# A change to a kernel

A Trainium2 kernel in raw Bass. Each change is traced through the code before it is run; then its result is given, and at the end why.

## The inputs

From the reference program:

~~~python
D_MODEL = 1024
BATCH = 1
SEQ = 256
DEPTH = 1
DEC_BATCH = 8
DEC_SEQ = 4
PAST_LEN = 2048
PAGE_SIZE = 128
ML_H = 4
ML_DK = 128
ML_DV = 128
ML_W = ML_H * ML_DV
MLSTM_CHUNK = 64
GD_H = 4
GD_DK = 128
GD_DV = 128
GD_W = GD_H * GD_DV
GD_CONV_CH = 2 * GD_H * GD_DK + GD_W
CONV_W = 4
GDN_CHUNK = 64
XA_H = 4
XA_DH = 128
XA_W = XA_H * XA_DH
MEM_LEN = 256
N_GROUPS = 4
EXPERTS_PER_GROUP = 4
N_EXPERTS = N_GROUPS * EXPERTS_PER_GROUP
TOP_K_IN_GROUP = 2
D_EXPERT = 512
EPS = 1e-6
IN_SIZES = (ML_H * ML_DK, ML_H * ML_DK, ML_W, ML_H, ML_H, ML_W,
            GD_CONV_CH, GD_H, GD_H, GD_W,
            XA_W,
            D_MODEL, D_MODEL, D_MODEL)
N_IN = sum(IN_SIZES)
kernel_name = 'hybrid_mlstm_gdn_memxattn_hmoe_step'
~~~

The reference program's inputs, by name, type and shape:

~~~text
x_prompt: float32 [1, 256, 1024]
x_sample: float32 [8, 4, 1024]
mem_prompt: float32 [1, 256, 1024]
cache_mem_k: float32 [1, 8, 256, 4, 128]
cache_mem_v: float32 [1, 8, 256, 4, 128]
state_mlstm_C: float32 [1, 8, 4, 128, 128]
state_mlstm_n: float32 [1, 8, 4, 128]
state_mlstm_m: float32 [1, 8, 4]
state_gdn_S: float32 [1, 8, 4, 128, 128]
state_gdn_conv: float32 [1, 8, 3, 1536]
norm_mix: float32 [1, 1024]
w_in: float32 [1, 1024, 7696]
b_igate: float32 [1, 4]
b_fgate: float32 [1, 4]
mlstm_norm: float32 [1, 512]
conv_w: float32 [1, 4, 1536]
a_log: float32 [1, 4]
dt_bias: float32 [1, 4]
gdn_norm: float32 [1, 128]
mem_norm: float32 [1, 1024]
w_mem_kv: float32 [1, 1024, 1024]
w_br_mlstm: float32 [1, 512, 1024]
w_br_gdn: float32 [1, 512, 1024]
w_br_xattn: float32 [1, 512, 1024]
w_out: float32 [1, 1024, 1024]
norm_ffn: float32 [1, 1024]
w_router_group: float32 [1, 1024, 4]
b_router_group: float32 [1, 4]
w_router_expert: float32 [1, 1024, 16]
b_router_expert: float32 [1, 16]
w_exp_gate: float32 [1, 16, 1024, 512]
w_exp_up: float32 [1, 16, 1024, 512]
w_exp_down: float32 [1, 16, 512, 1024]
final_norm: float32 [1024]
~~~

## The kernel

This version passes the check below. Parts that the changes do not touch are left out, as marked.

~~~python
from contextlib import ExitStack
import numpy as np
import concourse.bass as bass
from concourse import mybir
F32 = mybir.dt.float32
I32 = mybir.dt.int32
ALU = mybir.AluOpType
ACT = mybir.ActivationFunctionType
AX = mybir.AxisListType
D = 1024
KD = D // 128
SEQ, NB, DS = 256, 8, 4
NS = NB * DS
T = SEQ + NS
TILES = [(0, 128), (128, 128), (SEQ, NS)]
H, DH = 4, 128
W = H * DH
DA = DH + 1
L = 64
NCH = SEQ // L + NB
# ... lines 21 to 46 left out
C_ID, C_NEGP, C_NEGS, C_LVL = 0, 128, 256, 288
# ... lines 48 to 59 left out
def constants():
# ... lines 61 to 63 left out
    t[:, C_NEGP:C_NEGP + 128] = np.where((s // L == l // L) & (s <= l), 0, NEG)
# ... lines 65 to 76 left out
    t[:, C_RST:C_RST + T] = np.where(n < SEQ, n % L != 0, n % DS != 0)
# ... lines 78 to 81 left out
def build(nc, a, out):
# ... lines 83 to 95 left out
    PS = ctx.enter_context(nc.psum_tensor("PS", [128, 8, 512], F32))
    ident = cst[:, C_ID:C_ID + 128]
    at = [0]
# ... lines 99 to 145 left out
    def bank_of(name):
        return PS[:, uses[name][0], :]
    def freed(name):
        return free[uses[name][0]]
# ... lines 150 to 159 left out
    S = {}
# ... lines 161 to 215 left out
    kT, p = spare(p, 128, W)
# ... lines 217 to 249 left out
    raw, p = place(A0, 128, 3, W)
    kb, p = place(p, 128, W)
    kbg, p = place(p, 128, W)
# ... lines 253 to 255 left out
    Ak = [dG, gtmp]
    AT, p = place(p, 128, W)
    Tm, p = place(p, 128, W)
    Um, p = place(p, 128, W)
    Xm, p = place(p, 128, W)
# ... lines 261 to 409 left out
        before = UNIT_SLOT.count(s_)
# ... lines 411 to 450 left out
    PART_AT = [{"raw": "GG", "forms": "B", "KK": "GG", "X0": "B", "X1": "G", "X2": "G", "X3": "B", "X4": "G", "X5": "G",
                "wT": "B", "vn0": "GG", "vn1": "BGGB", "hb": "GGGG"},
               {"raw": "B", "forms": "G", "KK": "G", "X0": "B", "X1": "G", "X2": "G", "X3": "B", "X4": "B", "X5": "G",
                "wT": "G", "vn0": "BGG", "vn1": "BGGB", "hb": "GGGG"},
               {"raw": "B", "forms": "G", "KK": "G", "X0": "B", "X1": "GG", "wT": "B", "vn": "GG", "hb": "GGGG"}]
# ... lines 456 to 470 left out
    def _(pe):
# ... lines 472 to 477 left out
        def turn_rows(j, banks):
            n = NS if j == 2 else 128
            for hf, b in enumerate(banks):
                o = use(("xT", j, hf), b)
                for c in range(4):
                    ins = pe.transpose(o[:, c * n:(c + 1) * n],
                                       xin[0:n, j, 512 * hf + 128 * c:512 * hf + 128 * c + 128],
                                       ident[0:n, 0:n])
# ... lines 486 to 491 left out
        pe.transpose(o[:, 0:NV], vrow, ident[0:NV, 0:NV]).then_inc(full[6], 1)
# ... lines 493 to 529 left out
        for hf in range(2):
            o = use(("KT", hf), 4 + hf)
            for h in range(2):
                for m in range(2):
                    ins = pe.transpose(o[:, 256 * h + 128 * m:256 * h + 128 * m + 128],
                                       memk[:, m, 128 * (2 * hf + h):128 * (2 * hf + h) + 128], ident)
# ... lines 536 to 539 left out
        for c in range(NCT):
            ins = pe.transpose(o[:, c * nr:(c + 1) * nr], crow[:, 128 * c:128 * c + 128], ident[0:nr, 0:nr])
# ... lines 542 to 554 left out
        for j, (name, b) in enumerate((("cols", 7), ("dec", 6))):
            o = use(name, b)
            for t, (t0, n) in enumerate(TILES):
                ins = pe.transpose(o[0:n, 128 * t:128 * t + 128], STK[j][:, t0:t0 + n], ident)
# ... lines 559 to 564 left out
        def masked_rows(name, b, row, t):
# ... lines 566 to 568 left out
            pe.matmul(o[0:n, 0:H * n].rearrange("p (h l) -> p h l", h=H), ident[0:n, 0:n],
# ... lines 570 to 574 left out
        def turn(name, b, src, n):
            o = use(name, b)
            for h in range(H):
                ins = pe.transpose(o[:, h * n:(h + 1) * n], src[:, 128 * h:128 * h + 128], ident[0:n, 0:n])
# ... lines 579 to 593 left out
        def first_forms(t):
# ... lines 595 to 598 left out
            turn(("kT", t), 1, k_t[0:n, t, :], n)
# ... lines 600 to 624 left out
        def turn_keys(b):
            pe.wait_ge(sg(f"Kb{b % 4}"), 16 * (b // 4 + 1))
            for g in range(2):
                bk = 5 * g
                o = use(("KbT", b, g), bk)
                for h in (2 * g, 2 * g + 1):
                    for m in range(2):
                        ins = pe.transpose(o[:, MEM * (h % 2) + 128 * m:MEM * (h % 2) + 128 * m + 128],
                                           Kb[b % 4][:, m, 128 * h:128 * h + 128], ident)
# ... lines 634 to 646 left out
        def turn_probabilities(t):
            pe.wait_ge(sg("pr"), t + 1)
            for m in range(2):
                bk = 1 + m + 2 * t
                o = use(("prT", t, m), bk)
                for h in range(H):
                    ins = pe.transpose(o[:, 128 * h:128 * h + 128], pr[:, h, 128 * m:128 * m + 128], ident)
# ... lines 654 to 664 left out
        for t, (t0, n) in enumerate(TILES):
# ... lines 666 to 670 left out
            pe.wait_ge(*taken(("kT", t)))
# ... lines 672 to 690 left out
            if t < 2:
                for c in range(2):
                    r = slice(L * c, L * c + L)
# ... lines 694 to 699 left out
                    for h in range(H):
                        ins = pe.matmul(oo[h // 2][r, (h % 2) * DA:(h % 2 + 1) * DA],
                                        qwx[:, h * n + L * c:h * n + L * c + L], Cp[:, h, :],
# ... lines 703 to 758 left out
        pe.transpose(o[0:NB * H + H, 0:128], nst, ident).then_inc(full[3], 1)
# ... lines 760 to 776 left out
        for g in range(3):
            b = (0, 5, 0)[g]
            o = use(("tail", g), b)
            for c in range(4):
                ins = pe.transpose(o[0:HIST * (NB + 1), 128 * c:128 * c + 128], tailT[:, 4 * g + c, :], ident)
            ins.then_inc(full[b], 1)
        def turn_sample_probabilities():
            pe.wait_ge(sg("pr"), 3)
            o = use("spT", 4)
            for m in range(2):
                ins = pe.transpose(o[:, 128 * m:128 * m + 128], pr[:, 0, 128 * m:128 * m + 128], ident)
            ins.then_inc(full[4], 1)
        def read_caches():
            pe.wait_ge(*taken("spT"))
            o = use("hcs", 4)
            for b in range(NB):
                v = Vb[b] if b < 4 else Kb[b - 4]
                pe.wait_ge(*((sg(f"Vb{b}"), 16) if b < 4 else (sg(f"Kb{b - 4}"), 48)))
                for m in range(2):
                    for h in range(H):
                        ins = pe.matmul(o[NS * h:NS * h + NS, 0:128],
                                        spT[:, m, 128 * b + NS * h:128 * b + NS * h + NS],
                                        v[:, m, 128 * h:128 * h + 128],
                                        start=(b == 0 and m == 0), stop=(b == NB - 1 and m == 1))
            ins.then_inc(full[4], 1)
        def turn_samples():
            pe.wait_ge(*taken("hcs"))
            o = use("hcsT", 4)
            pe.transpose(o[:, 0:128], hcs, ident).then_inc(full[4], 1)
        def gate_half(j, c, half):
            if half == 0:
                merges[0] += 1
                if c % 4 == 0:
                    pe.wait_ge(*unit_ready(("gate", j, c // 4)))
                use(("mg", j, c), 5 + merges[0] % 2)
            b = uses[("mg", j, c)][0]
            w = unit(("gate", j, c // 4))
            for k in range(4 * half, 4 * half + 4):
                ins = pe.matmul(PS[:, b, 0:T], w[:, 512 * k + 128 * (c % 4):512 * k + 128 * (c % 4) + 128], hT[:, k, :],
                                start=(k == 0), stop=(k == KD - 1))
            if half:
                ins.then_inc(full[b], 1)
                unit_last[("gate", j, c // 4)] = ("mg", j, c)
        def branch(j, c, b=7):
            if c == 0:
                pe.wait_ge(*unit_ready(("br", j)))
            o = use(("mb", j, c), b)
            for k in range(H):
                ins = pe.matmul(o[:, 0:T], unit(("br", j))[:, D * k + 128 * c:D * k + 128 * c + 128], brT[j][:, k, :],
                                start=(k == 0), stop=(k == H - 1))
            ins.then_inc(full[b], 1)
            unit_last[("br", j)] = ("mb", j, c)
        def part(which):
            n = parts_done[which]
            parts_done[which] += 1
            if which == "G" and n < 2 * len(GATES):
                gate_half(*GATES[n // 2], n % 2)
            if which == "B" and n < len(BRANCHES):
                assert parts_done["G"] >= 2 * n + 2
                branch(*BRANCHES[n])
        def part_at(t, point):
            for which in PART_AT[t][point]:
                part(which)
        parts_done, merges = {"G": 0, "B": 0}, [0]
        turn_sample_probabilities()
        pe.wait_ge(sg("rowG"), 1)
        pe.wait_ge(sg("cvT"), 3)
        def turn_raw(t):
            t0, n = TILES[t]
            for g in range(3):
                b = (2, 3, 0)[g]
                o = use(("raw", t, g), b)
                for c in range(4):
                    ins = pe.transpose(o[0:n, 128 * c:128 * c + 128], cvT[:, 4 * g + c, t0:t0 + n], ident)
                ins.then_inc(full[b], 1)
            masked_rows(("dG", t), 1, rowG, t)
        def states_out(h):
            pe.wait_ge(sg("vnb"), h + 1)
            for g in range(2):
                o = use(("So2", h, g), g)
# ... lines 857 to 862 stand in the diff
        turn_raw(0)
        read_caches()
        for t, (t0, n) in enumerate(TILES):
            part_at(t, "raw")
            if t == 0:
                turn_samples()
            pe.wait_ge(sg("gq"), 4 * t + 1)
            turn(("kT2", t), 4, raw[0:n, 1, :], n)
            pe.wait_ge(sg("gq"), 4 * t + 2)
            turn(("kbT", t), 2, kb[0:n, :], n)
            pe.wait_ge(sg("gq"), 4 * t + 3)
            turn(("qT2", t), 3, raw[0:n, 0, :], n)
            pe.wait_ge(sg("gq"), 4 * t + 4)
            turn(("qdT", t), 0, qd[0:n, :], n)
            part_at(t, "forms")
            pe.wait_ge(*taken(("kT2", t)))
            pe.wait_ge(*taken(("kbT", t)))
# ... lines 880 to 888 stand in the diff
            part_at(t, "KK")
            nl = 2 if t == 2 else LEVELS
            for k in range(nl):
                pe.wait_ge(sg("ATk"), lv(t, k) + 1)
# ... lines 893 to 901 stand in the diff
                if k == 0:
                    continue
                pe.wait_ge(*taken(("X", t, k)))
                if k > 1:
# ... lines 906 to 926 stand in the diff
            if t < 2:
                for c in range(2):
                    r = slice(L * c, L * c + L)
                    o = use(("vn", t, c), 4)
# ... lines 931 to 937 stand in the diff
                        pe.wait_ge(*taken(("So", t, c - 1) if c else ("So", t - 1, 1)))
                    else:
                        pe.wait_ge(sg("S0"), 1)
                    for h in range(H):
                        hc = slice(h * n + L * c, h * n + L * c + L)
                        hv = slice(128 * h, 128 * h + 128)
                        ins = pe.matmul(o[r, hv], kbT[:, hc], Sp[:, hv], start=False, stop=(h == H - 1),
                                        skip_group_check=True)
                    ins.then_inc(full[4], 1)
                    part_at(t, f"vn{c}")
                    pe.wait_ge(*taken(("vn", t, c)))
                    o = use(("So", t, c), 0)
                    for h in range(H):
                        hv = slice(128 * h, 128 * h + 128)
                        ins = pe.matmul(o[:, hv], kd[r, hv], vn[r, hv], start=True, stop=True)
                    ins.then_inc(full[0], 1)
                    o = use(("go", t, c), 1)
                    for h in range(H):
                        hc = slice(h * n + L * c, h * n + L * c + L)
                        hv = slice(128 * h, 128 * h + 128)
                        pe.matmul(o[r, hv], qdT[:, hc], Sp[:, hv], start=(h == 0), stop=False,
                                  skip_group_check=True)
                        ins = pe.matmul(o[r, hv], QKT[r, hc], vn[r, hv], start=False, stop=(h == H - 1),
                                        skip_group_check=True)
                    ins.then_inc(full[1], 1)
                turn_raw(t + 1)
                part_at(t, "hb")
            else:
                hc = [slice(h * n, (h + 1) * n) for h in range(H)]
                hv = [slice(128 * h, 128 * h + 128) for h in range(H)]
                hp = [slice(NS * h, NS * h + NS) for h in range(H)]
                for h in range(H):
                    pe.wait_ge(sg(f"Ss_in{h}"), 16)
                pe.wait_ge(sg("qdm"), 1)
                o = use("go2", 1)
                for b in range(NB):
                    for h in range(H):
                        pe.matmul(o[hp[h], 0:DH], qdm[:, h, b, :], Ss[h][:, b, :], start=(b == 0), stop=False,
                                  skip_group_check=True)
                o2 = use("vn2", 4)
                for h in range(H):
                    pe.matmul(o2[hp[h], 0:DH], Um[0:n, hc[h]], raw[0:n, 2, hv[h]], start=True, stop=False,
                              skip_group_check=True)
                pe.wait_ge(sg("nwm"), 1)
                for b in range(NB):
                    for h in range(H):
                        ins = pe.matmul(o2[hp[h], 0:DH], nwm[:, h, b, :], Ss[h][:, b, :], start=False,
                                        stop=(b == NB - 1), skip_group_check=True)
                ins.then_inc(full[4], 1)
                part_at(t, "vn")
                pe.wait_ge(*taken("vn2"))
                for h in range(H):
                    ins = pe.matmul(o[hp[h], 0:DH], QKT[0:n, hc[h]], vns[:, hv[h]], start=False, stop=True,
                                    skip_group_check=True)
                ins.then_inc(full[1], 1)
                part_at(t, "hb")
        for which in rest_of(parts_done):
            part(which)
        turn_out(2)
        for c in (6, 7):
            for half in range(2):
                gate_half(1, c, half)
        states_out(0)
        pe.wait_ge(*taken(("hbT", 2)))
        for c in range(KD):
            branch(1, c, (7, 5, 6)[c % 3])
            if c in STATE_AT:
                states_out(STATE_AT[c])
        def project_out(t, nn):
            b = 2 + OUT_ORDER.index((t, nn)) % 4
            if (t, nn) != OUT_ORDER[0]:
                project(("out", nn), mixT, (t,), (b,))
                return
            pe.wait_ge(*unit_ready(("out", nn)))
            o = use((("out", nn), t), b)
            for k in range(KD):
                pe.wait_ge(sg("mixed"), k + 1)
                ins = pe.matmul(o, mixT[:, k, 128 * t:128 * t + 128], unit(("out", nn))[:, 512 * k:512 * k + 512],
                                start=(k == 0), stop=(k == KD - 1))
            ins.then_inc(full[b], 1)
        def turn_x2(t, hf):
# ... lines 1019 to 1021 left out
            for c in range(4):
                ins = pe.transpose(o[:, c * n:(c + 1) * n], x2[0:n, t, 512 * hf + 128 * c:512 * hf + 128 * c + 128],
                                   ident[0:n, 0:n])
# ... lines 1025 to 1033 left out
        def keep_busy(n):
            pe.wait_ge(free[3], count[3])
            for _ in range(n):
                pe.matmul(PS[:, 3, :], ident, cst[:, 0:512], start=True, stop=True)
# ... lines 1038 to 1081 left out
        def turn_slots(pr_, p, g):
# ... lines 1083 to 1087 left out
            for hf in range(2):
                pe.wait_ge(*gtaken("xT", 2 * pr_ + hf, p, g))
                o = gbank("xT", 2 * pr_ + hf)
                for c in range(4):
                    ins = pe.transpose(o[:, 128 * c:128 * c + 128],
                                       xg[pr_][:, 512 * hf + 128 * c:512 * hf + 128 * c + 128], ident)
# ... lines 1094 to 1132 left out
        def turn_weights(p):
            pe.wait_ge(sg("last_w"), p + 1)
            for pr_ in range(2):
                pe.wait_ge(*ltaken("pT", pr_, p))
                o = lbank("pT", pr_)
                for t, (t0, n) in enumerate(TILES):
                    ins = pe.transpose(o[:, t0:t0 + n], last_w[t][0:n, 128 * pr_:128 * pr_ + 128], ident[0:n, 0:n])
# ... lines 1140 to 1162 left out
        def turn_act(e, p, g):
# ... lines 1164 to 1166 left out
            for c in range(2):
                ins = pe.transpose(o[:, 128 * c:128 * c + 128], actb[:, e % 2, 128 * c:128 * c + 128], ident)
# ... lines 1169 to 1197 left out
    def _(sp):
# ... lines 1199 to 1201 left out
        sp.dma_start(ident, a["table"][:, C_ID:C_ID + 128]).then_inc(sg("id_in"), 16)
# ... lines 1203 to 1298 left out
    def _(pool):
# ... lines 1300 to 1375 left out
        for h in range(H):
            if h == 2:
                pool.wait_ge(*filled(("raw", 2, 2)))
# ... lines 1379 to 1393 left out
        def waited(p):
            if not isinstance(p, int):
                pool.wait_ge(sg("tick"), POOL_TICKS * (p - 1) + (ticks[0] + 1))
                pool.tensor_tensor(tick, ident[0:1, 0:1], ident[0:1, 0:1], ALU.mult).then_inc(sg("tick"), 1)
# ... lines 1398 to 1461 left out
    def _(act):
# ... lines 1463 to 1533 left out
        for t, (t0, n) in enumerate(TILES):
# ... lines 1535 to 1538 left out
            copy_out(("kT", t), kx[:, 0:H * n], bank_of(("kT", t))[:, 0:H * n])
# ... lines 1540 to 1661 left out
        def raw_out(t):
            n = TILES[t][1]
            for g in range(3):
                copy_out(("raw", t, g), raw[0:n, g, :], bank_of(("raw", t, g))[0:n, :])
# ... lines 1666 to 1680 left out
        for t, (t0, n) in enumerate(TILES):
            part_at(t, "raw")
            if t == 0:
                copy_out("hcsT", brT[2][:, :, SEQ:T], bank_of("hcsT")[:, 0:128].rearrange("p (h l) -> p h l", h=H))
            copy_out(("kT2", t), kT[:, 0:H * n], bank_of(("kT2", t))[:, 0:H * n])
# ... lines 1686 to 1698 left out
            for k in range(1, 2 if t == 2 else LEVELS):
                copy_out(("X", t, k), Xm[0:n, 0:H * n], bank_of(("X", t, k))[0:n, 0:H * n])
# ... lines 1701 to 1703 left out
            if t < 2:
                for c in range(2):
                    r = slice(L * c, L * c + L)
# ... lines 1707 to 1711 left out
                    copy_out(("go", t, c), Xm[r, :], bank_of(("go", t, c))[r, :], wait=False)
# ... lines 1713 to 1715 left out
            else:
# ... lines 1717 to 1723 left out
                for h in range(H):
                    ins = run(Xm[0:n, DH * h:DH * h + DH], bank_of("go2")[n * h:n * h + n, 0:DH], ACT.Copy)
# ... lines 1726 to 1834 left out
    def _(dve):
        tt, ts, stt = dve.tensor_tensor, dve.tensor_scalar, dve.scalar_tensor_tensor
# ... lines 1837 to 1872 left out
        dstep(stt(ROW_F, ROW_Z[:, 0, :], 0.0, ROW_E[:, 0, :], ALU.min, ALU.subtract))
# ... lines 1874 to 1881 left out
        def chunks_of(r):
            return r[:, 0:SEQ].rearrange("p (c s) -> p c s", c=SEQ // L)
# ... lines 1884 to 1887 left out
        dstep(tt(ROW_RS, ROW_I, ROW_BC, ALU.subtract))
        dstep(tt(ROW_RL, ROW_BC, ROW_M, ALU.subtract))
        nch = SEQ // L
        for part, c, n in ((chunks_of, nch, L), (steps_of, NB, DS)):
            rl, rs, g, m = part(ROW_RL), part(ROW_RS), part(ROW_G), part(ROW_M)
            tt(part(ROW_W), rs, bc(rl[:, :, n - 1:n], H, c, n), ALU.add)
            tt(part(ROW_KD), bc(g[:, :, n - 1:n], H, c, n), g, ALU.subtract)
# ... lines 1895 to 1912 left out
        idh = ident[64:64 + H, 64:64 + H].unsqueeze(2)
        for j, r in enumerate((STK_IW, STK_EG)):
            for c0, x in ((0, r[:, L - 1:SEQ:L]), (SEQ // L, r[:, SEQ + DS - 1:T:DS])):
# ... lines 1916 to 1966 left out
        for t, (t0, n) in enumerate(TILES):
# ... lines 1968 to 1970 left out
            dve.wait_ge(*filled(("kT", t)))
# ... lines 1972 to 2165 left out
        def squares(t):
            n = TILES[t][1]
            dve.wait_ge(*taken(("raw", t, 1)))
            tt(kd[0:n, :], raw[0:n, 0, :], raw[0:n, 0, :], ALU.mult)
            dstep(tt(kbg[0:n, :], raw[0:n, 1, :], raw[0:n, 1, :], ALU.mult))
            dve.tensor_reduce(hs4[0:n, 0, :], heads(kd[0:n, :]), AX.X, ALU.add)
            dve.tensor_reduce(hs4[0:n, 1, :], heads(kbg[0:n, :]), AX.X, ALU.add).then_inc(sg("gss"), 1)
        def out_squares(t):
            n = TILES[t][1]
            dve.wait_ge(*taken(("go", t, 1) if t < 2 else "go2"))
            dstep(tt(AT[0:n, :], Xm[0:n, :], Xm[0:n, :], ALU.mult))
            dve.tensor_reduce(hs4[0:n, 5, :], heads(AT[0:n, :]), AX.X, ALU.add).then_inc(sg("gs"), 1)
        def out_scaled(t):
            n = TILES[t][1]
            dve.wait_ge(sg("gs_r"), t + 1)
            dstep(tt(heads(Xm[0:n, :]), heads(Xm[0:n, :]), wide(hs4[0:n, 7, :], n), ALU.mult))
            tt(Xm[0:n, :], Xm[0:n, :], gout[0:n, t, :], ALU.mult).then_inc(sg("hb"), 1)
        def out_turned(t):
            t0, n = TILES[t]
            dve.wait_ge(*filled(("hbT", t)))
            ts(brT[1][:, :, t0:t0 + n], bank_of(("hbT", t))[:, 0:H * n].rearrange("p (h l) -> p h l", h=H),
               vecT[:, V_GD:V_GD + 1], 0.5, ALU.mult, ALU.mult).then_inc(freed(("hbT", t)), 1)
        squares(0)
        for t, (t0, n) in enumerate(TILES):
            q, k, v = (heads(raw[0:n, j, :]) for j in range(3))
            gq = sg("gq")
            dve.wait_ge(sg("gss_r"), t + 1)
            tt(k, k, wide(hs4[0:n, 3, :], n), ALU.mult).then_inc(gq, 1)
            dstep(ts(hs4[0:n, 2, :], hs4[0:n, 2, :], QSCALE, None, ALU.mult))
            dve.wait_ge(gq, 4 * t + 1)
            tt(heads(kb[0:n, :]), k, spread(COL_B, t, n), ALU.mult).then_inc(gq, 1)
            tt(q, q, wide(hs4[0:n, 2, :], n), ALU.mult).then_inc(gq, 1)
            dve.wait_ge(gq, 4 * t + 3)
            tt(heads(qd[0:n, :]), q, spread(COL_EG, t, n), ALU.mult).then_inc(gq, 1)
            dve.wait_ge(*filled(("kbT", t)))
            cp(kbT[:, 0:H * n], bank_of(("kbT", t))[:, 0:H * n]).then_inc(freed(("kbT", t)), 1)
            dve.wait_ge(*filled(("qdT", t)))
            cp(qdT[:, 0:H * n], bank_of(("qdT", t))[:, 0:H * n]).then_inc(freed(("qdT", t)), 1)
            if t:
                out_scaled(t - 1)
            blocks = lambda x: x[0:n, 0:H * n].rearrange("p (h l) -> p h l", h=H)
            idb = bc(ident[0:n, 0:n].unsqueeze(1), n, H, n)
            nl = 2 if t == 2 else LEVELS
            def between(lev):
                mk_ = cst[0:n, C_LVL + 128 * lev:C_LVL + 128 * lev + n]
                tt(blocks(Ak[lev % 2]), blocks(AT), bc(mk_.unsqueeze(1), n, H, n), ALU.mult) \
                    .then_inc(sg("ATk"), 1)
            dve.wait_ge(*taken(("dG", t)))
            dve.wait_ge(*filled(("KK", t)))
            tt(AT[0:n, 0:H * n], bank_of(("KK", t))[0:n, 0:H * n], dG[0:n, 0:H * n], ALU.mult) \
                .then_inc(freed(("KK", t)), 1)
            dve.wait_ge(*taken(("KK", t)))
            dve.wait_ge(*filled(("QK", t)))
            tt(QKT[0:n, 0:H * n], bank_of(("QK", t))[0:n, 0:H * n], dG[0:n, 0:H * n], ALU.mult) \
                .then_inc(freed(("QK", t)), 1)
            dve.wait_ge(*taken(("QK", t)))
            between(0)
            between(1)
            if t:
                out_turned(t - 1)
            else:
                dve.wait_ge(sg("tail_out"), 32)
                dve.memset(Sp, 0.0).then_inc(sg("S0"), 1)
            part_at(t, "raw")
            part_at(t, "forms")
            part_at(t, "KK")
            for lev in range(nl):
                if lev == 0:
                    dve.wait_ge(sg("ATk"), lv(t, 0) + 1)
                    dstep(tt(blocks(Um), idb, blocks(dG), ALU.subtract))
                    dve.wait_ge(*filled(("X", t, 0)))
                    tt(blocks(Tm), idb, bank_of(("X", t, 0))[0:n, 0:H * n].rearrange("p (h l) -> p h l", h=H),
                       ALU.subtract).then_inc(freed(("X", t, 0)), 1)
                    dve.wait_ge(*taken(("X", t, 0)))
                    if nl > 2:
                        between(2)
                    part_at(t, "X0")
                    if t == 2:
                        dve.wait_ge(*filled(("dG", 2)))
                    tt(heads(kds if t == 2 else kd[0:n, :]), k, spread(COL_KD, t, n), ALU.mult)
                    tt(heads(kbg[0:n, :]), heads(kb[0:n, :]), spread(COL_EG, t, n), ALU.mult)
                    tt(v, v, spread(COL_B, t, n), ALU.mult).then_inc(sg("gv"), 1)
                    continue
                if lev < nl - 1:
                    dve.wait_ge(*filled(("Y", t, lev)))
                    tt(Tm[0:n, 0:H * n], Tm[0:n, 0:H * n], bank_of(("Y", t, lev))[0:n, 0:H * n], ALU.subtract) \
                        .then_inc(freed(("Y", t, lev)), 1)
                    dve.wait_ge(*taken(("Y", t, lev)))
                dve.wait_ge(*filled(("YT", t, lev)))
                tt(Um[0:n, 0:H * n], Um[0:n, 0:H * n], bank_of(("YT", t, lev))[0:n, 0:H * n], ALU.subtract) \
                    .then_inc(freed(("YT", t, lev)), 1)
                dve.wait_ge(*taken(("YT", t, lev)))
                if lev + 2 < nl:
                    between(lev + 2)
                part_at(t, f"X{lev}")
            if t < 2:
                part_at(t, "wT")
                for c in range(2):
                    ch = 2 * t + c
                    part_at(t, f"vn{c}")
                    dve.wait_ge(*filled(("go", t, c)))
                    dve.wait_ge(*filled(("So", t, c)))
                    for h in range(H):
                        hv = slice(128 * h, 128 * h + 128)
                        ins = stt(Sp[:, hv], Sp[:, hv], gl[:, h, ch:ch + 1], bank_of(("So", t, c))[:, hv],
                                  ALU.mult, ALU.add)
                    ins.then_inc(freed(("So", t, c)), 1)
                    dve.wait_ge(*taken(("So", t, c)))
                if t == 1:
                    mark(sg("Spout"), 1)
                out_squares(t)
                squares(t + 1)
            else:
                brow = bc(cst[:, C_BROW:C_BROW + NB * n].rearrange("p (b l) -> p b l", b=NB).unsqueeze(1),
                          128, H, NB, n)
                masked = lambda dst, src: tt(dst, bc(src[:, 0:H * n].rearrange("p (h l) -> p h l", h=H).unsqueeze(2),
                                                     128, H, NB, n), brow, ALU.mult)
                masked(qdm, qdT).then_inc(sg("qdm"), 1)
                dve.wait_ge(*taken(("wT", t)))
                masked(nwm, kbT).then_inc(sg("nwm"), 1)
                part_at(t, "wT")
                dve.wait_ge(*taken("vn2"))
                masked_values(0)
                masked_values(1)
                part_at(t, "vn")
                out_squares(t)
        out_scaled(2)
        for which in rest_of(parts_done):
            part(which)
        out_turned(2)
        states_out(0)
        masked_values(2)
        dve.wait_ge(sg("sig_read"), len(BRANCHES))
        for c in range(KD):
            merge_out(1, c)
            if c in STATE_AT:
                states_out(STATE_AT[c])
                if STATE_AT[c] == 1:
                    masked_values(3)
        dve.wait_ge(sg("x2_in"), 48)
        def add_out(t, nn):
            name = (("out", nn), t)
            dve.wait_ge(*filled(name))
            if t < 2:
                xx = x2[:, t, 512 * nn:512 * nn + 512]
                ins = stt(xx, bank_of(name), 0.5, xx, ALU.mult, ALU.add)
            else:
                for c in range(4):
                    xx = x2[0:NS, t, 512 * nn + 128 * c:512 * nn + 128 * c + 128]
                    ins = stt(xx, bank_of(name)[NS * c:NS * c + NS, 0:128], 0.5, xx, ALU.mult, ALU.add)
            ins.then_inc(freed(name), 1)
        def x2T_out(t, hf):
            t0, n = TILES[t]
            dve.wait_ge(*filled(("x2T", t, hf)))
            tt(x2T[:, 4 * hf:4 * hf + 4, t0:t0 + n],
               bank_of(("x2T", t, hf))[:, 0:4 * n].rearrange("p (c l) -> p c l", c=4),
               bc(vecT[:, V_FFN + 4 * hf:V_FFN + 4 * hf + 4].unsqueeze(2), 128, 4, n), ALU.mult) \
                .then_inc(freed(("x2T", t, hf)), 1)
        add_out(0, 0)
        add_out(0, 1)
        add_out(2, 0)
        add_out(2, 1)
        x2T_out(0, 0)
        x2T_out(0, 1)
        add_out(1, 0)
        x2T_out(2, 0)
        x2T_out(2, 1)
        dstep(dve.memset(LG, 0.0))
        add_out(1, 1)
        x2T_out(1, 0)
        x2T_out(1, 1)
        dve.wait_ge(sg("rst"), 3)
        dve.wait_ge(*filled("lg"))
        for t, (t0, n) in enumerate(TILES):
# ... lines 2340 to 2352 left out
        tt(rtmp, LG[:, :, 0:G], w4(rt1[:, 0, :]), ALU.subtract).then_inc(sg("lge"), 1)
# ... lines 2354 to 2362 left out
        tt(rt1[:, 4, :], rt1[:, 2, :], rt1[:, 1, :], ALU.subtract).then_inc(sg("top"), 1)
# ... lines 2364 to 2562 left out
~~~

## The check

Each version is built for the chip and then run in the instruction-level simulator with its race detector on. The run must end, and the outputs must be finite and agree with the reference within bounds. A version can fail by a data race, a semaphore race, a deadlock, NaN or inf, wrong values, a read of memory that it has not written, or a refusal by the build. The simulator fills memory that was never written with NaN and refuses most reads of bytes that still belong to an earlier tile.

## Change 1, to the kernel above

~~~diff
--- before.py
+++ after.py
@@ -857,6 +857,9 @@
                 pe.matmul(o, kds[:, 128 * h:128 * h + 128],
                           vnb[h % 2][:, 4 * g:4 * g + 4, :].rearrange("p b v -> p (b v)"),
                           start=True, stop=True).then_inc(full[g], 1)
+        def in_chunks(t):
+            n, m = TILES[t][1], min(L, TILES[t][1])
+            return [(h, slice(c, c + m), slice(h * n + c, h * n + c + m)) for h in range(H) for c in range(0, n, m)]
         def turn_out(t):
             pe.wait_ge(sg("hb"), t + 1)
             turn(("hbT", t), 1, Xm[0:TILES[t][1], :], TILES[t][1])
@@ -880,9 +883,8 @@
             pe.wait_ge(*taken(("qT2", t)))
             for name, b, x in ((("KK", t), 3, kbT), (("QK", t), 4, qT)):
                 o = use(name, b)
-                for h in range(H):
-                    ins = pe.matmul(o[0:n, h * n:(h + 1) * n], kT[:, h * n:(h + 1) * n], x[:, h * n:(h + 1) * n],
-                                    start=True, stop=True)
+                for h, r, hc in in_chunks(t):
+                    ins = pe.matmul(o[r, hc], kT[:, hc], x[:, hc], start=True, stop=True)
                 ins.then_inc(full[b], 1)
             if t:
                 turn_out(t - 1)
@@ -893,9 +895,8 @@
                 if k:
                     pe.wait_ge(*taken(("X", t, 0) if k == 1 else ("Y", t, k - 1)))
                 o = use(("X", t, k), 0)
-                for h in range(H):
-                    ins = pe.matmul(o[0:n, h * n:(h + 1) * n], Ak[k % 2][0:n, h * n:(h + 1) * n],
-                                    ident[0:n, 0:n] if k == 0 else Tm[0:n, h * n:(h + 1) * n],
+                for h, r, hc in in_chunks(t):
+                    ins = pe.matmul(o[r, hc], Ak[k % 2][r, hc], ident[r, r] if k == 0 else Tm[r, hc],
                                     start=True, stop=True)
                 ins.then_inc(full[0], 1)
                 part_at(t, f"X{k}")
@@ -906,21 +907,18 @@
                     pe.wait_ge(*taken(("YT", t, k - 1)))
                 if k < nl - 1:
                     o = use(("Y", t, k), 2)
-                    for h in range(H):
-                        ins = pe.matmul(o[0:n, h * n:(h + 1) * n], Um[0:n, h * n:(h + 1) * n],
-                                        Xm[0:n, h * n:(h + 1) * n], start=True, stop=True)
+                    for h, r, hc in in_chunks(t):
+                        ins = pe.matmul(o[r, hc], Um[r, hc], Xm[r, hc], start=True, stop=True)
                     ins.then_inc(full[2], 1)
                 o = use(("YT", t, k), 1)
-                for h in range(H):
-                    ins = pe.matmul(o[0:n, h * n:(h + 1) * n], Xm[0:n, h * n:(h + 1) * n],
-                                    Um[0:n, h * n:(h + 1) * n], start=True, stop=True)
+                for h, r, hc in in_chunks(t):
+                    ins = pe.matmul(o[r, hc], Xm[r, hc], Um[r, hc], start=True, stop=True)
                 ins.then_inc(full[1], 1)
             pe.wait_ge(*taken(("YT", t, nl - 1)))
             pe.wait_ge(sg("gv"), t + 1)
             o = use(("wT", t), 3)
-            for h in range(H):
-                ins = pe.matmul(o[:, h * n:(h + 1) * n], kbg[0:n, 128 * h:128 * h + 128],
-                                Um[0:n, h * n:(h + 1) * n], start=True, stop=True)
+            for h, r, hc in in_chunks(t):
+                ins = pe.matmul(o[:, hc], kbg[r, 128 * h:128 * h + 128], Um[r, hc], start=True, stop=True)
             ins.then_inc(full[3], 1)
             part_at(t, "wT")
             pe.wait_ge(*taken(("QK", t)))
@@ -931,7 +929,7 @@
                     for h in range(H):
                         hc = slice(h * n + L * c, h * n + L * c + L)
                         hv = slice(128 * h, 128 * h + 128)
-                        pe.matmul(o[r, hv], Um[0:n, hc], raw[0:n, 2, hv], start=(h == 0), stop=False,
+                        pe.matmul(o[r, hv], Um[r, hc], raw[r, 2, hv], start=(h == 0), stop=False,
                                   skip_group_check=True)
                     pe.wait_ge(*taken(("wT", t)))
                     if t or c:
~~~

### Trace

1. The diff in order.
   - `in_chunks(t)` is new: it yields (h, rows r, columns hc).
   - KK (bank 3) and QK (bank 4) write `o[r, hc]`.
   - X (bank 0) contracts `Ak[k % 2][r, hc]` with `ident[r, r]` or `Tm[r, hc]`.
   - Y (bank 2) and YT (bank 1) use `Um[r, hc]` and `Xm[r, hc]`.
   - wT (bank 3) contracts `kbg[r, ...]` with `Um[r, hc]`, output `o[:, hc]`.
   - vn (bank 4) reads `Um[r, hc], raw[r, 2, hv]`.
   - No semaphore, wait or bank number changes.

2. `in_chunks` by hand. For t=0, n=128 and m=64. The first trips are (0, 0:64, 0:64) and (0, 64:128, 64:128). A middle trip is (2, 0:64, 256:320). The last is (3, 64:128, 448:512). That makes eight. For t=2, n=32 and m=32, so c is only 0, r=0:32 and hc=32h:32h+32. These are exactly the old four matmuls. `h` is rebound in the `for`, and later loops set their own. `ins` ends as the last issued matmul, and the single `then_inc(full[b], 1)` sits after the loop, so the counts are the old ones. The PSUM page says matmuls complete in program order, so the last one covers all eight.

3. Which results are dropped? In t<2 the blocks with row chunk different from column chunk are no longer computed. The mask is `(s // L == l // L) & (s <= l)`, else NEG, so dG vanishes there and AT used to be block diagonal. Levels then solve within a chunk, so Tm, Um and Xm were block diagonal. In X, Y, YT, wT and vn each skipped product had a zero factor, and KK and QK only lose whole off-diagonal blocks, so the diagonal blocks are unchanged.

4. What do DVE and ACT now read off the diagonal? `tt(AT[0:n, 0:H * n], bank_of(("KK", t))..., dG...)` still reads 128 by 512. Were those bytes ever written? Bank 3 was last filled by `turn(("qT2", t), 3, raw[0:n, 0, :], n)`, four transposes over all 128 partitions and 512 columns. Bank 4 was filled by kT2 in the same way. Both are finite, and finite times zero is zero, so AT and QKT keep zeros there. No NaN enters.

5. X in bank 0: qdT filled all 512 columns earlier in this t. `tt(blocks(Tm), idb, bank X0, ALU.subtract)` therefore leaves minus qdT values in Tm's off-diagonal blocks. Does any reader take them? X takes `Tm[r, hc]`, diagonal only. ACT copies the full bank into Xm, but Y and YT take `Xm[r, hc]`. DVE's in-place subtracts are elementwise, so rubbish stays in its own block.

6. Bank 2 holds kbT off the diagonal, all 512 columns. Bank 1 holds the masked rows of dG for t=0, and hbT of t-1 afterwards, also all columns. Um's unused blocks for t=0 thus collect the NEG-sized value once per level. Could that reach inf? The value of NEG is in a left-out line. A handful of subtractions overflows only if it lies near the fp32 limit, and nothing printed says so. The blocks never enter a matmul.

7. All matmul readers of Um for t<2: Y, YT, wT with `Um[r, hc]`, and vn with `Um[r, hc]`. In vn, c=1, h=3 gives hc=448:512 and r=64:128, the diagonal block. For t=2, `Um[0:n, hc[h]]` reads 32 by 32 blocks fully written. QKT is read as `QKT[r, hc]`, diagonal, and for t=2 in full. Xm is rewritten by `copy_out(("go", t, c), Xm[r, :], ...)` before hb. The stale blocks reach no output.

8. Do the cleared written-bits forbid the stale read? In the old loop, head 3's `start=True` cleared the bits over the whole bank and its quadrants, heads 0 to 2 included, and DVE still read them all. The PSUM page says only bits are cleared and the data stays. The new reads of qdT or kT2 data stand on the same state. Since every group is start and stop in one matmul, no partial sum is lost between chunks.

9. Ordering of the stale bytes: the writes of qdT, kT2, qT2 and kbT are earlier on PE than the `full` increment that DVE awaits for KK or X. The later PE writer of the bank goes through `use`, whose waits are unchanged; its body is left out. DVE's full-bank read ends before its `freed` increment. This closes the cross-engine race.

10. Operand legality. `Ak[..][64:128, hc]` and `ident[64:128, 64:128]` both start at partition 64, output at 64. The passing go matmul has the same shape: `o[r, hv], QKT[r, hc], vn[r, hv]`. KK with K=128 and output rows 64:128 matches `o[r, hv], kbT[:, hc]`. wT with K=64 and 128 output partitions matches So's `kd[r, hv]`. vn's `Um[r]` and `raw[r]` share their start. Output widths are 32, 64 or 128 columns within one bank.

11. Two TensorE writes from different row tiles. X, Y and YT alternate array rows 0 to 63 and 64 to 127 into one bank, but onto output partitions 0:64 and 64:128, different quadrants. wT is sharper: (0, 0:64) writes `o[:, 0:64]` and (0, 64:128) writes `o[:, 64:128]`, both on all four quadrants of bank 3, from different row tiles, with no wait between. The PSUM page reports that such a pair raises the collision on silicon. Does the check see it? All eight are on one engine in queue order, and that page says matmuls start and complete in program order, so an order-based detector finds two disjoint writes by one engine. Whether the simulator models row-tile overlap is not shown. This stays an open risk, and the only one.

12. Forecast: diagonal values are kept, stale reads are finite and confined, and counts are unchanged. The riskiest new access is the full-bank read of partly written banks, closed by the 512-column transposes before it and by the `[r, hc]` readers. The row-tile pair in wT is the remaining doubt. A pass is expected.

Verdict before the run: it passes the check (chance of passing: 71 in 100).

### Result

The version failed with a data race.

~~~text
PsumBankConflict: PSUM bank conflict (core 0): PE WRITE(PS) and the earlier PE WRITE(PS) both use PSUM bank 3, partitions 0-31, and nothing orders them: the earlier instruction is PE instruction #1093 and engine PE is only synchronized with PE instructions through #1092. PSUM collision: two Tensor Engine matmuls from different row tiles (stationary operands at SBUF partitions 0 and 64, tiling mode 64x128) write the same PSUM bank quadrant (partitions 0-127 and 0-127) without ordering. The PE array runs different row tiles of one tiling mode concurrently; on trn2 this is NRT error 1004 (PSUM_COLLISION) at 4 or more fp32 columns per matmul and silently wrong sums at 1-2 columns.
Prior Instruction I-1447 :  PE Matmult wait:S[free3]>=17 out=[dt.float32@PS_set+1536:[[4096, 128], [1, 64]]] in=[dt.float32@arena_set+15056:[[19056, 64], [1, 64]], dt.float32@arena_set+4096:[[19056, 64], [1, 128]]] start_tensor_calc=True stop_tensor_calc=True tile_size=(64, 128) tile_position=(0, 0) 
Current Instruction I-1448 :  PE Matmult out=[dt.float32@PS_set+1600:[[4096, 128], [1, 64]]] in=[dt.float32@arena_set+1234704:[[19056, 64], [1, 64]], dt.float32@arena_set+1223680:[[19056, 64], [1, 128]]] start_tensor_calc=True stop_tensor_calc=True tile_size=(64, 128) tile_position=(64, 0) 
~~~

## Trying a fix

Step 11 found it: I-1447 and I-1448 are wT's head-0 chunks, row tiles 0 and 64, both on bank 3's quadrants. Restoring K=128 also requires exact zeros in Um's off-diagonal blocks, so DVE must subtract only YT's diagonal blocks. The other chunked products never share quadrants across row tiles.

~~~diff
--- before.py
+++ after.py
@@ -918,6 +918,7 @@
             pe.wait_ge(sg("gv"), t + 1)
             o = use(("wT", t), 3)
-            for h, r, hc in in_chunks(t):
-                ins = pe.matmul(o[:, hc], kbg[r, 128 * h:128 * h + 128], Um[r, hc], start=True, stop=True)
+            for h in range(H):
+                hc = slice(h * n, (h + 1) * n)
+                ins = pe.matmul(o[:, hc], kbg[0:n, 128 * h:128 * h + 128], Um[0:n, hc], start=True, stop=True)
             ins.then_inc(full[3], 1)
             part_at(t, "wT")
@@ -2251,6 +2252,9 @@
                     dve.wait_ge(*taken(("Y", t, lev)))
                 dve.wait_ge(*filled(("YT", t, lev)))
-                tt(Um[0:n, 0:H * n], Um[0:n, 0:H * n], bank_of(("YT", t, lev))[0:n, 0:H * n], ALU.subtract) \
-                    .then_inc(freed(("YT", t, lev)), 1)
+                for c in range(0, n, L):
+                    r = slice(c, min(c + L, n))
+                    ins = tt(blocks(Um)[r, :, r], blocks(Um)[r, :, r], blocks(bank_of(("YT", t, lev)))[r, :, r],
+                             ALU.subtract)
+                ins.then_inc(freed(("YT", t, lev)), 1)
                 dve.wait_ge(*taken(("YT", t, lev)))
                 if lev + 2 < nl:
~~~

wT again uses one full row tile, so no two row tiles meet in bank 3. Um starts as identity minus a block-diagonal matrix, and only diagonal blocks are updated, so K=128 adds zeros. One increment still follows the last subtraction, as in the Sp loop. Remaining risks are slicing the three-dimensional views and vn's row tile 64 followed by K=128, for which go is a passing precedent. Neither seems likely to fail. Chance of passing: 90 in 100.

The patched version passed the check.

The pass confirms that full-height contraction in `wT` clears the collision, with subtraction confined to Um's diagonal blocks so that the values stay right; the patched version was not run on a chip. That Um starts block diagonal rests on AT, which `between(0)` multiplies by the level-0 mask into `Ak[0]` (dG's buffer), being exactly zero off the diagonal blocks, since dG vanishes there. The patch cures the fault without adding a wait. It gives up the chunked `wT` for t < 2, and DVE's subtraction there becomes two instructions per level. The DVE hunk was not tested alone. The narrow vn product stays.

## Why change 1 failed

The deciding rule is on the Trainium skill's PSUM page: two TensorE writes from different row tiles of one tiling mode into one bank and quadrant, with nothing to order them, collide, even at disjoint columns, so a chip would be harmed too. Before the change, each `wT` matmul took its rows from partition 0, `kbg[0:n, ...]`, so consecutive writes came from the same row tile and queue order was enough.

The trace in hindsight. Step 11 found the pair and then discounted it to an open risk, because "all eight are on one engine in queue order". In-order start and completion does not keep the writes apart: the tensor engine page shows row-tiled matmuls overlapping, with starts about 4 ns apart. The step left the outcome to whether the simulator models it, which the message shows it does, and step 12 then called the full-bank stale read the riskiest new access.

Step 10's match of wT to So's `kd[r, hv]` holds for operand legality, but it does not carry over to ordering. In So all four heads share one `r`, and the two chunks are separated by waits such as `taken(("vn", t, c))`. For t < 2 the wT loop changes `r` on every trip.

Step 11 was right on X, Y and YT, whose row tiles write different quadrants. The patched version keeps those loops, and the narrow vn as well.

To carry over. When a contraction is split into row ranges starting at different partitions, compare the output partitions of neighbouring matmuls: two row tiles of one tiling mode may not write the same PSUM bank and quadrant without a wait or an explicit drain, even at disjoint columns and on one queue. If the split is undone, recheck that the unused blocks read again are still zero.
